# A change to a kernel

A Trainium2 kernel in raw Bass. Each change is traced through the code before it is run; then its result is given, and at the end why.

## The inputs

From the reference program:

~~~python
D_MODEL = 2048
BATCH = 1
SEQ = 512
DEPTH = 1
MIX_W = D_MODEL
ATT_W = MIX_W // 2
HEAD_DIM = 128
N_ATT_HEADS = ATT_W // HEAD_DIM
CONV_W = MIX_W // 4
CONV_TAPS = 3
POOL_W = MIX_W - ATT_W - CONV_W
POOL_WINDOWS = (2, 4, 8, 16)
POOL_GROUP = POOL_W // len(POOL_WINDOWS)
Q_BLOCK = 128
LN_EPS = 1e-5
DEEPNORM_ALPHA = (2 * DEPTH) ** 0.25
DEEPNORM_BETA = (8 * DEPTH) ** -0.25
IN_WIDTHS = (ATT_W, ATT_W, ATT_W, ATT_W, N_ATT_HEADS,
             CONV_W, CONV_W, CONV_W, CONV_W, POOL_W, POOL_W)
IN_W = sum(IN_WIDTHS)
IN_SPLITS = tuple(sum(IN_WIDTHS[:i + 1]) for i in range(len(IN_WIDTHS) - 1))
CHUNK = 64
D_MIX = D_MODEL
ATTN_WIDTH = D_MIX // 2
SSD_WIDTH = D_MIX - ATTN_WIDTH
ATTN_HEAD_DIM = 128
ATTN_Q_HEADS = ATTN_WIDTH // ATTN_HEAD_DIM
ATTN_KV_HEADS = 2
ROPE_THETA = 500000.0
ROPE_PARTIAL_DIV = 4
IDX_HEADS = 16
IDX_HEAD_DIM = 64
IDX_TOPK_MAX = 256
SSD_HEAD_DIM = 64
SSD_HEADS = SSD_WIDTH // SSD_HEAD_DIM
SSD_GROUPS = 4
SSD_STATE = 128
SSD_CONV = 4
def setup_inputs(seed=0):
    out = dict(first_inputs(seed))
    for name, value in second_inputs(seed + 1).items():
        if name != "x":
            out[name + "_2"] = value
    return out
def setup_inputs(seed=0):
    import zlib
    import numpy as np
    out = dict(_drawn_inputs(seed))
    spreads = {}
    factors = {'pool_scale': 4.027, 'conv_b_2': 8.0, 'd_skip_2': 2.692, 'ln_b_2': 5.569}
    for name, (base, spread) in spreads.items():
        noise = np.random.default_rng([zlib.crc32(name.encode()), seed]).standard_normal(out[name].shape)
        drawn = base * np.exp(spread * noise) if base else spread * noise
        out[name] = __import__('jax').numpy.asarray(drawn.astype(out[name].dtype))
    for name, factor in factors.items():
        out[name] = (out[name] * factor).astype(out[name].dtype)
    return out
~~~

## The kernel

This version passes the check below. Parts that the changes do not touch are left out, as marked.

~~~python
from contextlib import ExitStack, contextmanager
import concourse.bass as bass
from concourse import mybir
import numpy as np
P = 128
S = 512
D = 2048
QB = S // P
KT = D // P
UNIT = 1024
UK = UNIT // P
HEADS = 8
SSD_HEADS = 16
# ... lines 14 to 22 left out
T_HEAD1 = 1
T_CONV = T_HEAD1 + 4 * HEADS
T_POOL = T_CONV + 4 * 4
T_BACK1 = T_POOL + 2 * 4
T_MISC = T_BACK1 + 16
T_SSD = T_MISC + 1
# ... lines 29 to 31 left out
T_BACK2 = T_HEAD2 + 2 * HEADS
# ... lines 33 to 37 left out
BACK_TILES = 16
X_CUTS = [(0, 2), (2, 4), (4, 8), (8, 12), (12, KT)]
PC = {}
# ... lines 41 to 45 left out
class Steps:
    def __init__(self, eng, sem):
        self.eng, self.sem, self.n, self.off = eng, sem, 0, 0
    def __call__(self, ins):
        ins.then_inc(self.sem, 1)
# ... lines 51 to 53 left out
    def loop(self, start, end, per):
        n0 = self.n
        with self.eng.Fori(start, end) as i:
            self.off = (i - start) * per
            yield i
            assert self.n - n0 == per, (self.n - n0, per)
        self.off = 0
        self.n = n0 + per * (end - start)
def at(i, n=1):
# ... lines 63 to 74 stand in the diff
        def sem(name):
            return ctx.enter_context(nc.semaphore(name))
        planes_hi = sb("planes_hi", [P, KT, S], fp32r)
# ... lines 78 to 90 left out
        bias = sb("bias", [P, QB, S])
        probs = sb("probs", [P, QB, S])
        probsT = sb("probsT", [P, QB, S])
        wide = sb("wide", [P, D])
        rope_q = sb("rope_q", [P, 2, S])
        ident = sb("ident", [P, P])
        upper = sb("upper", [P, P])
        last_row = sb("last_row", [P, P])
        ones = sb("ones", [P, P])
        par = sb("par", [P, NPAR])
        cumT = sb("cumT", [SSD_HEADS, S])
        cumN = sb("cumN", [P, QB, 16])
        dtN = sb("dtN", [P, QB, 16])
        wN = sb("wN", [P, QB, 16])
        ecumN = sb("ecumN", [P, QB, 16])
        widxN = sb("widxN", [P, QB, 16])
        chunk_decay = sb("chunk_decay", [P, QB, 16])
# ... lines 108 to 112 left out
        rstd = sb("rstd", [P, QB, 2])
        top8 = sb("top8", [P, QB, 8])
# ... lines 115 to 121 stand in the diff
        gamma1 = [kT[:, 0, :], kT[:, 1, :], rope_q[:, 0, :], rope_q[:, 1, :]]
        beta1 = [vN[:, 0, :, :].rearrange("p j n -> p (j n)"), vN[:, 1, :, :].rearrange("p j n -> p (j n)"), qT, vT]
# ... lines 124 to 130 left out
        def row(r):
# ... lines 132 to 136 left out
        XBC = [probs, feats]
        Z = [[probsT[:, 0, :], probsT[:, 1, :]], [feats[:, 4, :], feats[:, 5, :]]]
        LB = [tmp[:, :], probsT[:, 2, :]]
        EB = [probsT[:, 3, :], qT[:, :]]
# ... lines 141 to 143 left out
        banks = [ctx.enter_context(nc.psum_tensor(f"bank{i}", [P, S], fp32)) for i in range(8)]
        ACC, B, O, M = banks[0:2], banks[2:6], banks[6], banks[7]
        SETS = [B, [ACC[1], ACC[0], O, M]]
        BACK_SETS = [SETS, SETS[::-1]]
        TURNED = [B, B, [O, M, B[0], B[1]], [B[2], B[3], O, M]]
        SCORES = [[B[1], B[2], B[3]], [B[0], O, M]]
        raw_loaded = [sem(f"raw_loaded{s}") for s in range(4)]
        hi_ready, lo_ready, unit_used = sem("hi_ready"), sem("lo_ready"), sem("unit_used")
# ... lines 152 to 157 left out
        consts, waits_passed = sem("consts"), sem("waits_passed")
        plane_hi, planes_ready = sem("plane_hi"), sem("planes_ready")
# ... lines 160 to 166 stand in the diff
        gate_exp, feat_done = sem("gate_exp"), sem("feat_done")
        v_turned, v_ready = sem("v_turned"), sem("v_ready")
# ... lines 169 to 173 left out
        rest_normed, rows_summed = sem("rest_normed"), sem("rows_summed")
        rows_turned, rows_stored = sem("rows_turned"), sem("rows_stored")
        rest_scaled, act_scaled, bank_scaled = sem("rest_scaled"), sem("act_scaled"), sem("bank_scaled")
        ln1_loaded = [sem(f"ln1_loaded{db}") for db in range(4)]
        prep_turn, prep_turned = sem("prep_turn"), sem("prep_turned")
        prep_ready, decay_spread = sem("prep_ready"), sem("decay_spread")
        idx_roped, idx_scored, idx_summed = sem("idx_roped"), sem("idx_scored"), sem("idx_summed")
        relu_done = sem("relu_done")
        keys_found, keys_taken = sem("keys_found"), sem("keys_taken")
        k_roped, q_roped = sem("k_roped"), sem("q_roped")
# ... lines 184 to 248 left out
        def _(pe):
            def mm(o, a, b, start=True, stop=True):
                return nc.tensor.matmul(o, a, b, start=start, stop=stop)
# ... lines 252 to 254 left out
            def project_first():
                pe.wait_ge(first_ready, 2)
                for e in range(KT):
# ... lines 258 to 264 left out
                    if k == UK - 1:
                        fg_last.then_inc(unit_used, 1)
# ... lines 267 to 269 left out
                last.then_inc(unit_used, 2)
            def project(tile, acc_before, planes_cut=None, between=None):
                m, p = tile
                if acc_before is not None:
                    pe.wait_ge(acc_taken, acc_before)
                for u in range(2):
                    s = 2 * p + u
                    pe.wait_ge(lo_ready, 4 * m + s - 3)
                    for k in range(UK):
                        e = u * UK + k
                        if planes_cut is not None:
                            pe.wait_ge(planes_ready, planes_cut(e))
                        hi, lo = w_hi[:, s, P * k:P * k + P], w_lo[:, s, P * k:P * k + P]
                        mm(ACC[p][:, :], hi, planes_hi[:, e, :], e == 0, False)
                        mm(ACC[p][:, :], hi, planes_lo[:, e, :], False, False)
                        last = mm(ACC[p][:, :], lo, planes_hi[:, e, :], False, e == KT - 1)
# ... lines 286 to 309 stand in the diff
                    n = P * (i + 1)
                    mm(B[i][:, 0:n], qT[:, P * i:n], kT[:, g, 0:n]).then_inc(scores_done, 1)
# ... lines 312 to 317 left out
            def head_pv(a, g, dst=O):
                pe.wait_ge(probsT_ready, a + 1)
                for j in range(QB):
                    last = mm(dst[:, P * j:S], vN[:, g, j, :], probsT[:, j, P * j:S], j == 0, j == QB - 1)
                last.then_inc(pv_done, 1)
            def turn_v(dst, src):
# ... lines 324 to 341 stand in the diff
                pe.wait_ge(cum_ready, 1)
                for i in range(QB):
                    last = turn(O[:, 8 * i:8 * i + 8], cumT[0:HEADS, P * i:P * i + P])
                last.then_inc(cum_turned, 1)
# ... lines 346 to 352 stand in the diff
                attn_start1(a)
                project(tile_at(T_HEAD1, 4 * h), first - 1)
                project(tile_at(T_HEAD1, 4 * h + 1), first)
# ... lines 356 to 362 stand in the diff
            project(tile_at(T_CONV, 1), T_CONV)
# ... lines 364 to 371 left out
            def pool_window(g):
                pe.wait_ge(pool_in, 4 - g)
                mm(O[:, :], poolw[:, g, :], tmp[:, :]).then_inc(pool_done, 1)
# ... lines 375 to 379 left out
            def back_products(blk, db, n, s, k, r):
                e, rows, o = BACK_ORDER[blk][n], slice(P * r, P * r + P), BACK_SETS[blk][db % 2][r][:, :]
# ... lines 382 to 417 left out
            def turn_rows(r):
# ... lines 419 to 424 left out
                for b in range(4):
                    if r == 1:
                        pe.wait_ge(planes_ready, 32 + b + 1)
                    if r == 2 and b >= 2:
                        pe.wait_ge(planes_ready, 32 + 4 + b - 1)
                    if r == 3:
                        pe.wait_ge(planes_ready, 32 + 4 + b + 3)
                    for k in range(4):
                        last = turn(TURNED[r][b][:, P * k:P * k + P], feats[:, 4 * r + b, P * k:P * k + P])
                    last.then_inc(rows_turned, 1)
            project_back(0, T_BACK1, {0: lambda: pool_window(0)},
# ... lines 436 to 450 stand in the diff
                        last = turn(M[:, c:c + 16], src[:, P * i:P * i + P])
                last.then_inc(prep_turned, 1)
            def spread_decay():
                pe.wait_ge(prep_ready, 1)
                mm(O[:, 0:64], last_row[:, :], ecumN[:, :, :].rearrange("p c h -> p (c h)")).then_inc(decay_spread, 1)
            def idx_scores(t):
                pe.wait_ge(idx_roped, t + 1)
                for i in range(1, QB):
# ... lines 459 to 461 left out
                    for half in range(2):
# ... lines 463 to 465 left out
                        mm(SCORES[half][i - 1][:, 0:n], QI[t][lanes, P * i:n], k_idx[lanes, 0:n]).then_inc(idx_scored, 1)
            def ssd_tile(n):
                project(tile_at(T_SSD, n), T_SSD + n - SK - 1)
            def ssd_turn(g):
                xbc = XBC[g % 2]
                pe.wait_ge(silu_done, 6 * g + 4)
                for c in range(QB):
                    chunk = slice(P * c, P * c + P)
                    last = mm(B[0][:, chunk], xbc[:, 0, chunk], xbc[:, 1, chunk])
                last.then_inc(ssd_mm, 1)
                for src, dst in ((0, B[3]), (2, O), (3, M)):
# ... lines 477 to 482 left out
            def ssd_states(g):
                pe.wait_ge(ssd_vec, VEC_STEPS * g + 3)
                for c in range(QB - 1):
                    dst = (B[3] if c < 2 else O)[:, 256 * (c % 2):256 * (c % 2) + 256]
                    last = mm(dst, vT[:, P * c:P * c + P], states[:, c, :])
                last.then_inc(ssd_mm, 1)
            def ssd_spread(g, r):
                pe.wait_ge(ssd_vec, VEC_STEPS * g + (4, 6, 10, 13)[r])
                mm([M, O][r % 2][:, :], ones[0:SSD_HEADS, :], gT[0:SSD_HEADS, :]).then_inc(ssd_mm, 1)
            def ssd_head(g, r):
                pe.wait_ge(ssd_vec, VEC_STEPS * g + (10, 13, 15, 16)[r])
                lanes = slice(64 * (r % 2), 64 * (r % 2) + 64)
                dst, L, E = B[1 + r // 2], LB[r % 2], EB[r % 2]
# ... lines 496 to 501 left out
            def ssd_squares(g):
                pe.wait_ge(ssd_vec, VEC_STEPS * g + 17)
                mm(M[:, :], ones[:, :], LB[0], True, False)
                mm(M[:, :], ones[:, :], LB[1], False, True).then_inc(ssd_mm, 1)
            for it in range(GROUPS + 1):
# ... lines 507 to 510 left out
                    ssd_squares(g - 1)
# ... lines 512 to 529 stand in the diff
                if g >= 0:
# ... lines 531 to 546 left out
            pe.wait_ge(acc_taken, T_KV + 4 - SK)
# ... lines 548 to 569 left out
        def _(act):
            step = Steps(act, act_steps)
            def signal(ins, s, value):
                ins.then_inc(s, 1)
                act.wait_ge(s, value)
# ... lines 575 to 577 left out
            def round_unit(m, s):
                act.wait_ge(unit_used, 4 * m + s - 3)
                act.wait_ge(raw_loaded[s], 16 * m if s < 2 else 16 * (m + 1))
                signal(nc.scalar.activation(w_hi[:, s, :], raw[:, s, :], ACT.Copy), hi_ready, 4 * m + s - 3)
            def turn_round(tile, end=False):
                m, p = tile
                if not end:
                    for u in range(2):
                        round_unit(m + 1, 2 * p + u)
            def take(tile, dst, count):
                m, p = tile
                act.wait_ge(unit_used, 4 * m + 2 * p + 2)
# ... lines 590 to 592 left out
            def head_exps(a):
                for i in range(QB):
                    n = P * (i + 1)
                    act.wait_ge(logits_ready, 4 * a + i + 1)
# ... lines 597 to 604 stand in the diff
            signal(nc.scalar.activation(fg_w[:, :, 0:HEADS], fg_raw, ACT.Copy), first_hi, 1)
            for c, (k0, k1) in enumerate(X_CUTS):
# ... lines 607 to 617 left out
            act.wait_ge(unit_used, 2)
            signal(nc.scalar.activation(xs, M[0:HEADS, :], ACT.Identity,
                                        bias=par[0:HEADS, PC["b_f"]:PC["b_f"] + 1]), acc_taken, 1)
            act.wait_ge(fg_turn, 1)
            step(nc.scalar.activation(ls, ls, ACT.Exp))
            signal(nc.scalar.activation(ls, ls, ACT.Ln, bias=1.0), fg_turn, 2)
            for j, dst in enumerate((qT[:, :], kT[:, 0, :], vT[:, :], gT[:, :])):
# ... lines 625 to 634 stand in the diff
                    if j == 3:
                        act.wait_ge(feat_done, h)
# ... lines 637 to 639 left out
            def conv_tiles(j):
                for k, dst in enumerate((qT[:, :], kT[:, 0, :], vT[:, :], gT[:, :])):
                    t = tile_at(T_CONV, k, j, 4)
                    turn_round(t)
                    if k == 0:
                        act.wait_ge(feat_done, HEADS + j)
                    take(t, dst, T_CONV + 4 * j + k + 1)
                exp_gate(HEADS + j + 1)
            for k, dst in enumerate((qT[:, :], kT[:, 0, :], vT[:, :], gT[:, :])):
                t = tile_at(T_CONV, k)
                turn_round(t)
                if k == 3:
                    act.wait_ge(feat_done, HEADS)
                take(t, dst, T_CONV + k + 1)
            exp_gate(HEADS + 1)
            act.wait_ge(feat_done, HEADS)
# ... lines 656 to 658 left out
            for n in range(4):
                for k, dst in enumerate((gT[:, :], padded[:, 16:16 + S])):
# ... lines 661 to 666 stand in the diff
                    if k == 0:
                        exp_gate(HEADS + 4 + n + 1)
# ... lines 669 to 675 stand in the diff
                        act.wait_ge(feat_done, 16 * (blk + 1))
                    cut_hi(BACK_ORDER[blk][n], 16 + 32 * blk + n + 1)
# ... lines 678 to 687 left out
                if blk:
                    for db in range(4):
                        cols = slice(S * db, S * db + S)
                        act.dma_start(gamma1[db][:, :], ln1[0:1, cols].to_broadcast([P, S])).then_inc(ln1_loaded[db], 16)
                        act.dma_start(beta1[db][:, :], ln1[1:2, cols].to_broadcast([P, S])).then_inc(ln1_loaded[db], 16)
                    act.dma_start(gamma, ln2[0:1, :].to_broadcast([P, D])).then_inc(ln_loaded, 16)
                    act.dma_start(beta, ln2[1:2, :].to_broadcast([P, D])).then_inc(ln_loaded, 16)
# ... lines 695 to 716 left out
                            .then_inc(rows_stored, 16)
# ... lines 718 to 733 stand in the diff
                def store_z(r):
                    act.wait_ge(rest_scaled, r + 1)
                    act.dma_start(h_rows[P * r:P * r + P, :], row(r)).then_inc(rows_stored, 16)
# ... lines 737 to 753 left out
                else:
                    for r in range(QB):
                        root(r)
                        scale_rows(r, norm_part(r, 0))
# ... lines 758 to 770 stand in the diff
            signal(nc.scalar.activation(R[1], R[1], ACT.Ln, bias=1.0), prep_turn, 2)
# ... lines 772 to 774 left out
            def ssd_tile(it, k):
# ... lines 776 to 780 left out
                if it == GROUPS:
                    if k == 0:
                        act.wait_ge(feat_done, 16 + 2 * (it - 1))
# ... lines 784 to 832 left out
            act.wait_ge(feat_done, 16 + 2 * GROUPS)
# ... lines 834 to 851 left out
            t = tile_at(T_HEAD2, 1)
# ... lines 853 to 870 stand in the diff
            step = Steps(dve, dve_steps)
            def signal(ins, s, value):
                ins.then_inc(s, 1)
                dve.wait_ge(s, value)
            def stt(o, a, scalar, b, op0, op1):
                return V.scalar_tensor_tensor(out=o, in0=a, scalar=scalar, in1=b, op0=op0, op1=op1)
            def waited():
                dve.sem_inc(waits_passed, 1)
            def col(name, i=0):
                return par[:, at(PC[name] + i)]
# ... lines 881 to 883 left out
            def cut_lo(k, value):
                dve.wait_ge(plane_hi, value)
                signal(V.tensor_sub(planes_lo[:, k, :], feats[:, k, :], planes_hi[:, k, :].bitcast(fp32)),
                       planes_ready, value)
# ... lines 888 to 901 stand in the diff
                    dve.wait_ge(scores_done, 4 * a + i + 1)
                    step(stt(probs[:, i, 0:n], B[i][:, 0:n], -SCALE, bias[:, i, 0:n], MULT, ADD))
# ... lines 904 to 908 left out
            def head_scale(a):
                for i in range(QB):
                    n = P * (i + 1)
                    dve.wait_ge(probs_ready, 4 * a + i + 1)
                    step(V.reciprocal(rinv[:, i:i + 1], rowsum[:, i:i + 1]))
                    signal(V.tensor_scalar(probs[:, i, 0:n], probs[:, i, 0:n], rinv[:, i:i + 1], None, MULT),
                           probs_scaled, 4 * a + i + 1)
            def head_take_turned(a):
                dve.wait_ge(probs_turned, a + 1)
                for j in range(QB):
                    ins = V.tensor_copy(probsT[:, j, P * j:S], B[j][:, P * j:S])
# ... lines 920 to 923 left out
            def head_finish(a, tile, count, src=O):
                dve.wait_ge(pv_done, a + 1)
                signal(V.tensor_mul(feats[:, at(tile), :].rearrange("p a n -> p (a n)"), src[:, :], gate[:, :]),
                       feat_done, count)
# ... lines 928 to 946 left out
            dve.wait_ge(unit_used, 2)
# ... lines 948 to 954 left out
            step(stt(xs, xs, 0.0, ls, MIN, SUB))
# ... lines 956 to 962 stand in the diff
                logit_bias(a)
                head_softmax(a)
                head_gate(a + 1)
# ... lines 966 to 972 stand in the diff
            head_softmax(a)
# ... lines 974 to 993 left out
            for n, g in enumerate((3, 2, 1, 0)):
# ... lines 995 to 1001 stand in the diff
                    dst = bufs[lev % 2]
                    sh = 1 << lev
                    step(V.tensor_add(dst[:, 16:16 + S], src[:, 16:16 + S], src[:, 16 - sh:16 - sh + S]))
                    src = dst
# ... lines 1006 to 1017 stand in the diff
                               MULT, ADD), rows_taken, 16 * blk + 4 * db + r + 1)
# ... lines 1019 to 1033 left out
                def row_done(r):
                    if r < QB - 1:
                        dve.wait_ge(rows_summed, (QB - 1) * blk + r + 1)
                    else:
                        dve.wait_ge(unit_used, 2 * (first + 16))
                    take_rows(3, r)
                    signal(V.bn_aggr(mv[:, r, :], stats[:, r, :, :]), var_ready, 4 * blk + r + 1)
                def scale_rest(r):
# ... lines 1042 to 1053 stand in the diff
                        dve.wait_ge(plane_hi, n)
                        signal(V.tensor_sub(planes_lo[:, 4 * b:4 * b + 4, P * r:P * r + P],
# ... lines 1056 to 1058 left out
                def finish_resid(db):
                    dve.wait_ge(resid_loaded[db % 2], 16 * (2 * blk + db // 2 + 1))
# ... lines 1061 to 1065 left out
                for db in range(3):
                    finish_resid(db)
                    dve.wait_ge(unit_used, 2 * (first + 4 * db + 4))
# ... lines 1069 to 1099 left out
            SK = BACK_TILES
            def rope(dst, src, lanes, table, mask, ins_signal, value, scratch):
# ... lines 1102 to 1105 left out
                ins = V.tensor_add(dst[0:lanes, :], dst[0:lanes, :], scratch[0:lanes, :])
                if ins_signal is None:
                    step(ins)
                else:
# ... lines 1110 to 1116 stand in the diff
            signal(stt(R[1], R[0], -1.0, R[0], MULT, MIN), prep_turn, 1)
            step(V.tensor_copy(R[3], gT[96:112, :]))
# ... lines 1119 to 1127 left out
            for c in range(QB):
                chunk, end = slice(P * c, P * c + P), P * c + P - 1
                ins = V.tensor_scalar(R[1][:, chunk], cumT[:, chunk], -1.0, cumT[:, end:end + 1], MULT, ADD)
                if c < QB - 1:
                    step(ins)
                else:
# ... lines 1134 to 1146 stand in the diff
            def silu_tile(n):
                it, k = divmod(n, 6)
                dve.wait_ge(acc_taken, T_SSD - SK + n + 1)
                if it == GROUPS:
                    rope(QI[k], QI[k], P, rope_i, swap8, idx_roped, k + 1, padded[:, 16:16 + S])
                    return
                if k < 4:
                    dst = XBC[it % 2][:, k, :]
                    ch = 4 * it + k
                    step(V.tensor_scalar(dst, padded[:, 16:16 + S], col("conv_w2", 4 * ch + 3), col("conv_b2", ch), MULT, ADD))
                    for c in (2, 1, 0):
                        ins = stt(dst, padded[:, 13 + c:13 + c + S], col("conv_w2", 4 * ch + c), dst, MULT, ADD)
# ... lines 1159 to 1162 left out
                else:
                    dst = Z[it % 2][k - 4]
# ... lines 1165 to 1167 left out
            def ssd_rows(g):
# ... lines 1169 to 1171 left out
                for t, src in ((0, O), (1, M)):
                    dve.wait_ge(ssd_mm, mm0 + 3 + t)
                    for col_of, dst in ((dtN, xdt), (wN, states)):
                        for h in range(2):
                            d = dst[:, :, P * t + 64 * h:P * t + 64 * h + 64]
                            x = src[:, :].rearrange("p (c f) -> p c f", c=QB)[:, :, 64 * h:64 * h + 64]
                            ins = V.tensor_mul(d, x, col_of[:, :, at(4 * g + 2 * t + h)].to_broadcast([P, QB, 64]))
# ... lines 1179 to 1185 left out
            def segments(g, r, value):
                for c in range(QB):
                    chunk = slice(P * c, P * c + P)
                    ins = stt(LB[r % 2][:, chunk], [M, O][r % 2][:, chunk], cumN[:, c, at(4 * g + r)], upper[:, :], SUB, ADD)
# ... lines 1190 to 1193 left out
            def operands(g, r, value):
                dve.wait_ge(ssd_exp, EXP_STEPS * g + 2 * r + 2)
                L, E = LB[r % 2], EB[r % 2]
# ... lines 1197 to 1210 left out
            def ssd_gated(g):
                dve.wait_ge(ssd_mm, MM_STEPS * g + 13)
                for t in range(2):
# ... lines 1214 to 1216 left out
                    ins = V.tensor_mul(sq, z, z)
# ... lines 1218 to 1226 left out
            for it in range(GROUPS + 1):
# ... lines 1228 to 1251 left out
                if it == 1:
                    dve.wait_ge(rope_i_loaded, 16)
                    rope(k_idx, k_idx, 64, rope_i, swap8, None, 0, bias[:, 0, :])
# ... lines 1255 to 1267 stand in the diff
                    operands(g, 2, 15)
# ... lines 1269 to 1273 left out
            def sum_scores(t):
                for i in range(1, QB):
                    for half in range(2):
# ... lines 1277 to 1280 left out
                        if t == 0 and half == 0:
                            ins = V.tensor_scalar(bias[:, i, 0:w], relu, wi, None, MULT)
                        else:
                            ins = stt(bias[:, i, 0:w], relu, wi, bias[:, i, 0:w], MULT, ADD)
# ... lines 1285 to 1294 left out
            for r in range(TOPK // 8):
                for i in range(1, QB):
# ... lines 1297 to 1299 left out
                    V.max(top8[:, i, :], bias[:, i, 0:n]).then_inc(keys_found, 1)
                for i in range(1, QB):
                    n = P * (i + 1)
                    dve.wait_ge(keys_found, 3 * r + i)
                    V.match_replace(bias[:, i, 0:n], top8[:, i, :], bias[:, i, 0:n], TAKEN).then_inc(keys_taken, 1)
# ... lines 1305 to 1311 left out
            dve.wait_ge(acc_taken, T_KV - SK + 2)
            rope(kT[:, 0, :], kT[:, 0, :], P, rope_q, swap16, None, 0, padded[:, 16:16 + S])
            rope(kT[:, 1, :], kT[:, 1, :], P, rope_q, swap16, k_roped, 1, padded[:, 16:16 + S])
            def rope_head(h):
# ... lines 1316 to 1339 stand in the diff
def rope_table(rows, cols):
    rot = cols // 4
    half = rot // 2
# ... lines 1343 to 1423 left out
~~~

## The check

Each version is built for the chip and then run in the instruction-level simulator with its race detector on. The run must end, and the outputs must be finite and agree with the reference within bounds. A version can fail by a data race, a semaphore race, a deadlock, NaN or inf, wrong values, a read of memory that it has not written, or a refusal by the build. The simulator fills memory that was never written with NaN and refuses most reads of bytes that still belong to an earlier tile.

## Change 1, to the kernel above

~~~diff
--- before.py
+++ after.py
@@ -63,12 +63,14 @@
     return bass.ds(i, n)
 def tile_at(first, n, i=0, per=0):
     return (first + n) // 2 + i * (per // 2), (first + n) % 2
-BACK_ORDER = [list(range(12)) + [15, 14, 13, 12], list(range(8, 16)) + list(range(8))]
+BACK_ORDER = [list(range(12)) + [15, 14, 13, 12], list(range(4)) + list(range(8, 16)) + list(range(4, 8))]
+EARLY = 4
 def block_kernel(nc, x_t, x_rows, w_fg, stream, params, pool_w, ln1, ln2, rope_idx, rope_qk, out):
     fp32, fp32r = mybir.dt.float32, mybir.dt.float32r
     ACT, ALU, AX = mybir.ActivationFunctionType, mybir.AluOpType, mybir.AxisListType.X
     MULT, ADD, SUB, MIN, MAX = ALU.mult, ALU.add, ALU.subtract, ALU.min, ALU.max
     h_rows = nc.dram_tensor("h_rows", [S, D], fp32, kind="Internal").ap()
+    cum_dram = nc.dram_tensor("cum_dram", [HEADS, S], fp32, kind="Internal").ap()
     with ExitStack() as ctx:
         def sb(name, shape, dt=fp32):
             return ctx.enter_context(nc.sbuf_tensor(name, shape, dt))
@@ -115,7 +117,7 @@
         ea = sb("ea", [SSD_HEADS, 1])
         sqrt_table = sb("sqrt_table", [P, 1])
         causal = rope_q[:, 1, :]
-        cum_row = rope_q[0:SSD_HEADS, 0, :]
+        cum_rows = rope_q[:, 0, :]
         poolw = probsT[:, 0, :].rearrange("p (g d) -> p g d", g=4)
         gamma = probsT[:, :, :].rearrange("p a b -> p (a b)")
         beta = wide[:, :]
@@ -160,7 +162,7 @@
         act_steps, dve_steps, pool_steps = sem("act_steps"), sem("dve_steps"), sem("pool_steps")
         fg_turn = sem("fg_turn")
         cum_ready, cum_turned = sem("cum_ready"), sem("cum_turned")
-        cum_row_ready, cum_spread = sem("cum_row_ready"), sem("cum_spread")
+        cum_stored, cum_loaded = sem("cum_stored"), sem("cum_loaded")
         scores_done, logits_ready = sem("scores_done"), sem("logits_ready")
         probs_ready, probs_scaled = sem("probs_ready"), sem("probs_scaled")
         probs_turned, probsT_ready, pv_done = sem("probs_turned"), sem("probsT_ready"), sem("pv_done")
@@ -286,24 +288,24 @@
                     last.then_inc(unit_used, 1)
                     if u == 0 and between is not None:
                         between()
-            def project_half(tile, half, acc_before=None):
+            def project_part(tile, row, rows, acc_before=None):
                 m, p = tile
                 if acc_before is not None:
                     pe.wait_ge(acc_taken, acc_before)
-                tokens = slice(256 * half, 256 * half + 256)
+                tokens = slice(P * row, P * (row + rows))
                 for u in range(2):
                     s = 2 * p + u
-                    if half == 0:
+                    if row == 0:
                         pe.wait_ge(lo_ready, 4 * m + s - 3)
                     for k in range(UK):
                         e = u * UK + k
                         if e % 4 == 0:
-                            pe.wait_ge(planes_ready, 32 + 4 * (2 * half + 1) + e // 4 + 1)
+                            pe.wait_ge(planes_ready, 32 + 4 * (row + rows - 1) + e // 4 + 1)
                         hi, lo = w_hi[:, s, P * k:P * k + P], w_lo[:, s, P * k:P * k + P]
                         mm(ACC[p][:, tokens], hi, planes_hi[:, e, tokens], e == 0, False)
                         mm(ACC[p][:, tokens], hi, planes_lo[:, e, tokens], False, False)
                         last = mm(ACC[p][:, tokens], lo, planes_hi[:, e, tokens], False, e == KT - 1)
-                    if half == 1:
+                    if row + rows == QB:
                         last.then_inc(unit_used, 1)
             def head_scores(g):
                 for i in range(QB):
@@ -324,18 +326,16 @@
                 for j in range(QB):
                     last = turn(dst[:, P * j:P * j + P], src[:, P * j:P * j + P])
                 last.then_inc(v_turned, 1)
-            def turn_and_spread(h):
+            def turn_head_v(h):
                 pe.wait_ge(acc_taken, T_HEAD1 + 4 * h + 3)
                 turn_v(M, vT)
-                pe.wait_ge(cum_row_ready, h + 1)
-                if h:
-                    pe.wait_ge(feat_done, h)
-                mm(O[:, :], ones[0:HEADS, :], cum_row[0:HEADS, :]).then_inc(cum_spread, 1)
             def attn_start1(a):
                 pe.wait_ge(acc_taken, T_HEAD1 + 4 * a + 2)
                 head_scores(0)
             def attn_pv1(a):
                 pe.wait_ge(v_ready, a + 1)
+                if a:
+                    pe.wait_ge(feat_done, a)
                 head_pv(a, 0)
             pe.wait_ge(consts, 1)
             def turn_cum():
@@ -346,7 +346,7 @@
             project_first()
             project(tile_at(T_HEAD1, 1), None)
             project(tile_at(T_HEAD1, 2), 2, between=turn_cum)
-            project(tile_at(T_HEAD1, 3), 3, between=lambda: turn_and_spread(0))
+            project(tile_at(T_HEAD1, 3), 3, between=lambda: turn_head_v(0))
             for h in range(1, HEADS):
                 a = h - 1
                 first = T_HEAD1 + 4 * h
@@ -356,7 +356,7 @@
                 head_turn(a)
                 project(tile_at(T_HEAD1, 4 * h + 2), first + 1)
                 attn_pv1(a)
-                project(tile_at(T_HEAD1, 4 * h + 3), first + 2, between=lambda: turn_and_spread(h))
+                project(tile_at(T_HEAD1, 4 * h + 3), first + 2, between=lambda: turn_head_v(h))
             a = HEADS - 1
             attn_start1(a)
             project(tile_at(T_CONV, 0), T_CONV - 1)
@@ -436,15 +436,17 @@
                          {(2, 0): lambda: turn_rows(0), (3, 2): lambda: turn_rows(1)})
             SK = BACK_TILES
             pe.wait_ge(rows_taken, 14)
-            project_half(tile_at(T_MISC, 0), 0, T_MISC - SK - 1)
+            project_part(tile_at(T_MISC, 0), 0, 1, T_MISC - SK - 1)
             turn_rows(2)
-            project_half(tile_at(T_SSD, 0), 0)
+            project_part(tile_at(T_SSD, 0), 0, 1)
+            project_part(tile_at(T_MISC, 0), 1, 1)
             turn_rows(3)
-            project_half(tile_at(T_MISC, 0), 1)
-            project_half(tile_at(T_SSD, 0), 1)
+            project_part(tile_at(T_SSD, 0), 1, 1)
+            project_part(tile_at(T_MISC, 0), 2, 2)
+            project_part(tile_at(T_SSD, 0), 2, 2)
             def prepare():
                 pe.wait_ge(prep_turn, 5)
-                srcs = [cumT[:, :]] + [probs[0:SSD_HEADS, k, :] for k in range(4)]
+                srcs = [cumT[:, :]] + [bias[0:SSD_HEADS, k, :] for k in range(4)]
                 for k, src in enumerate(srcs):
                     for i in range(QB):
                         c = 64 * k + 16 * i
@@ -512,18 +514,18 @@
                 if g >= 0:
                     ssd_turn(g)
                 ssd_tile(6 * it + 1)
-                if g < 0:
-                    prepare()
-                else:
+                if g >= 0:
                     ssd_states(g)
                     ssd_spread(g, 0)
                 ssd_tile(6 * it + 2)
                 if g < 0:
-                    spread_decay()
+                    prepare()
                 else:
                     ssd_spread(g, 1)
                 ssd_tile(6 * it + 3)
-                if g >= 0:
+                if g < 0:
+                    spread_decay()
+                else:
                     ssd_head(g, 0)
                     ssd_spread(g, 2)
                 ssd_tile(6 * it + 4)
@@ -597,8 +599,15 @@
                     signal(nc.scalar.activation(probs[:, i, 0:n], probs[:, i, 0:n], ACT.Exp, bias=nmax[:, i:i + 1],
                                                 scale=-1.0, accum_out=rowsum[:, i:i + 1]),
                            probs_ready, 4 * a + i + 1)
+            def load_cum_row(a):
+                act.dma_start(cum_rows, cum_dram[a:a + 1, :].to_broadcast([P, S])).then_inc(cum_loaded, 16)
             def cut_hi(k, value):
                 signal(nc.scalar.activation(planes_hi[:, k, :], feats[:, k, :], ACT.Copy), plane_hi, value)
+            def cut_early(blk, first):
+                act.wait_ge(unit_used, 2 * first - 1)
+                act.wait_ge(feat_done, 24 * blk + EARLY)
+                for n in range(EARLY):
+                    cut_hi(BACK_ORDER[blk][n], 16 + 32 * blk + n + 1)
             act.dma_start(par[:, :], params).then_inc(par_loaded, 16)
             act.wait_ge(fg_zeroed, 1)
             act.wait_ge(fg_loaded, 16)
@@ -625,10 +634,16 @@
                 t = tile_at(T_HEAD1, j)
                 turn_round(t)
                 take(t, dst, T_HEAD1 + j + 1)
-            act.wait_ge(cum_ready, 1)
+                if j == 1:
+                    act.wait_ge(cum_ready, 1)
+                    act.dma_start(cum_dram, cumT[0:HEADS, :]).then_inc(cum_stored, 16)
+                if j == 2:
+                    act.wait_ge(cum_stored, 16)
+                    load_cum_row(0)
             exp_gate(1)
-            with step.loop(1, HEADS, 0) as h:
+            for h in range(1, HEADS):
                 head_exps(h - 1)
+                load_cum_row(h)
                 for j, dst in enumerate((qT[:, :], kT[:, 0, :], vT[:, :], gT[:, :])):
                     t = tile_at(T_HEAD1, j, h, 4)
                     turn_round(t)
@@ -661,6 +676,8 @@
                     t = tile_at(T_POOL, 2 * n + k)
                     if 2 * n + k < 7:
                         turn_round(t)
+                    else:
+                        cut_early(0, T_BACK1)
                     if k == 0:
                         act.wait_ge(feat_done, HEADS + 4 + n)
                     take(t, dst, T_POOL + 2 * n + k + 1)
@@ -669,7 +686,7 @@
             def back_and_norm(blk, first, rows_in, after_cut):
                 act.wait_ge(unit_used, 2 * first)
                 act.wait_ge(feat_done, 16 * blk + 15)
-                for n in range(KT):
+                for n in range(EARLY, KT):
                     if n == KT - 1:
                         turn_round(tile_at(first, 0))
                         turn_round(tile_at(first, 1))
@@ -718,16 +735,16 @@
                 def cut_turned(r):
                     for b in range(4):
                         n, bank = 4 * r + b + 1, TURNED[r][b]
-                        if b < 2:
+                        if b < 3:
                             act.wait_ge(rows_turned, n)
                             for k in range(4):
                                 cols, e = bank[:, P * k:P * k + P], 4 * b + k
                                 ins = nc.scalar.activation(cols, cols, ACT.Identity,
                                                            bias=par[:, PC["ln1_b"] + e:PC["ln1_b"] + e + 1],
                                                            scale=par[:, PC["ln1_g"] + e:PC["ln1_g"] + e + 1])
-                            signal(ins, act_scaled, 2 * r + b + 1)
+                            signal(ins, act_scaled, 3 * r + b + 1)
                         else:
-                            act.wait_ge(bank_scaled, 2 * r + b - 1)
+                            act.wait_ge(bank_scaled, r + 1)
                         signal(nc.scalar.activation(
                             planes_hi[:, 4 * b:4 * b + 4, P * r:P * r + P],
                             bank[:, :].rearrange("p (k n) -> p k n", k=4), ACT.Copy), plane_hi, 32 + n)
@@ -758,13 +775,13 @@
                         if r:
                             store_rows(r - 1)
                     store_rows(QB - 1)
-            back_and_norm(0, T_BACK1, x_rows, {1: lambda: turn_round(tile_at(T_POOL, 7))})
+            back_and_norm(0, T_BACK1, x_rows, {EARLY: lambda: turn_round(tile_at(T_POOL, 7))})
             SK = BACK_TILES
             act.wait_ge(planes_ready, 48)
             act.dma_start(rope_q[:, :, :], rope_qk).then_inc(rope_q_loaded, 16)
             turn_round(tile_at(T_MISC, 0))
             take(tile_at(T_MISC, 0), gT[:, :], T_MISC - SK + 1)
-            R = [probs[0:SSD_HEADS, k, :] for k in range(4)]
+            R = [bias[0:SSD_HEADS, k, :] for k in range(4)]
             act.wait_ge(prep_turn, 1)
             step(nc.scalar.activation(ea[:, :], par[0:SSD_HEADS, PC["a_log"]:PC["a_log"] + 1], ACT.Exp))
             step(nc.scalar.activation(R[1], R[1], ACT.Exp))
@@ -853,18 +870,26 @@
             turn_round(t)
             take(t, gT[:, :], T_HEAD2 - SK + 2)
             exp_gate(17)
-            with step.loop(1, HEADS, 0) as h:
+            def head_tiles2(h):
                 head_exps(HEADS + h - 1)
                 t = tile_at(T_HEAD2, 0, h, 2)
                 turn_round(t)
                 act.wait_ge(q_roped, h)
                 take(t, tmp[:, :], T_HEAD2 - SK + 2 * h + 1)
                 t = tile_at(T_HEAD2, 1, h, 2)
-                turn_round(t)
+                if isinstance(h, int):
+                    round_unit(t[0] + 1, 2 * t[1])
+                    cut_early(1, T_BACK2)
+                    round_unit(t[0] + 1, 2 * t[1] + 1)
+                else:
+                    turn_round(t)
                 act.wait_ge(feat_done, 16 + 2 * GROUPS + h)
                 take(t, gT[:, :], T_HEAD2 - SK + 2 * h + 2)
                 exp_gate(17 + h)
-            back_and_norm(1, T_BACK2, h_rows, {3: lambda: head_exps(2 * HEADS - 1)})
+            with step.loop(1, HEADS - 1, 0) as h:
+                head_tiles2(h)
+            head_tiles2(HEADS - 1)
+            back_and_norm(1, T_BACK2, h_rows, {EARLY + 1: lambda: head_exps(2 * HEADS - 1)})
         @block.vector
         def _(dve):
             V = nc.vector
@@ -888,14 +913,11 @@
             def cut_back(blk, start, end):
                 for n in range(start, end):
                     cut_lo(BACK_ORDER[blk][n], 16 + 32 * blk + n + 1)
-            def pick_cum_row(a):
-                signal(V.tensor_scalar(cum_row[0:HEADS, :], cumT[0:HEADS, :], ident[0:HEADS, at(a)], None, MULT),
-                       cum_row_ready, a + 1)
             def logit_bias(a):
-                dve.wait_ge(cum_spread, a + 1)
+                dve.wait_ge(cum_loaded, 16 * (a + 1))
                 for i in range(QB):
                     n = P * (i + 1)
-                    step(stt(bias[:, i, 0:n], O[:, 0:n], cumN[:, i, at(a)], causal[:, S - n:S], SUB, ADD))
+                    step(stt(bias[:, i, 0:n], cum_rows[:, 0:n], cumN[:, i, at(a)], causal[:, S - n:S], SUB, ADD))
             def head_softmax(a):
                 for i in range(QB):
                     n = P * (i + 1)
@@ -956,7 +978,6 @@
             signal(V.tensor_tensor_scan(cumT[0:HEADS, :], probs[0:HEADS, 0, :], xs, 0.0, MULT, ADD), cum_ready, 1)
             dve.wait_ge(cum_turned, 1)
             step(V.tensor_copy(cumN[:, :, 0:HEADS], O[:, 0:32].rearrange("p (i h) -> p i h", i=QB)))
-            pick_cum_row(0)
             take_v(0, 1)
             with step.loop(1, HEADS, 18) as h:
                 a = h - 1
@@ -966,7 +987,6 @@
                 head_scale(a)
                 head_take_turned(a)
                 head_finish(a, a, a + 1)
-                pick_cum_row(h)
                 take_v(0, h + 1)
             a = HEADS - 1
             logit_bias(a)
@@ -995,7 +1015,7 @@
                 w = 2 << g
                 head_gate(HEADS + 4 + n + 1)
                 if g == 0:
-                    cut_back(0, 0, 2)
+                    cut_back(0, 0, EARLY)
                 dve.wait_ge(acc_taken, T_POOL + 2 * n + 2)
                 src = padded
                 for lev in range(g + 1):
@@ -1006,12 +1026,10 @@
                 step(stt(tmp[:, :], src[:, 16:16 + S], 1.0 / w, padded[:, 16:16 + S], MULT, SUB))
                 step(V.tensor_mul(tmp[:, 0:w - 1], src[:, 16:16 + w - 1], par[:, PC["inv_count"]:PC["inv_count"] + w - 1]))
                 signal(V.tensor_sub(tmp[:, 0:w - 1], tmp[:, 0:w - 1], padded[:, 16:16 + w - 1]), pool_in, n + 1)
-                if g == 0:
-                    cut_back(0, 2, 4)
                 dve.wait_ge(pool_done, n + 1)
                 signal(stt(feats[:, 12 + g, :], O[:, :], col("pool_scale", g), gate[:, :], MULT, MULT),
                        feat_done, 12 + n + 1)
-            cut_back(0, 4, KT)
+            cut_back(0, EARLY, KT)
             def back_and_norm(blk, first):
                 def take_rows(db, r):
                     signal(stt(feats[:, 4 * r + db, :], resid[db % 2][:, r, :], ALPHA, BACK_SETS[blk][db % 2][r][:, :],
@@ -1042,12 +1060,11 @@
                     part = half_row(r, 1)
                     signal(V.tensor_scalar(part, part, rstd[:, r, 0:1], rstd[:, r, 1:2], MULT, ADD), rest_scaled, r + 1)
                 def scale_turned(r):
-                    for b in (2, 3):
-                        dve.wait_ge(rows_turned, 4 * r + b + 1)
-                        for k in range(4):
-                            cols, e = TURNED[r][b][:, P * k:P * k + P], 4 * b + k
-                            ins = V.tensor_scalar(cols, cols, col("ln1_g", e), col("ln1_b", e), MULT, ADD)
-                        signal(ins, bank_scaled, 2 * r + b - 1)
+                    dve.wait_ge(rows_turned, 4 * r + 4)
+                    for k in range(4):
+                        cols, e = TURNED[r][3][:, P * k:P * k + P], 12 + k
+                        ins = V.tensor_scalar(cols, cols, col("ln1_g", e), col("ln1_b", e), MULT, ADD)
+                    signal(ins, bank_scaled, r + 1)
                 def cut_turned(r):
                     for b in range(4):
                         n = 32 + 4 * r + b + 1
@@ -1110,7 +1127,7 @@
                     signal(ins, ins_signal, value)
             swap8 = [i + 8 if i < 8 else i - 8 if i < 16 else i for i in range(32)]
             swap16 = [(i + 16) % 32 for i in range(32)]
-            R = [probs[0:SSD_HEADS, k, :] for k in range(4)]
+            R = [bias[0:SSD_HEADS, k, :] for k in range(4)]
             dve.wait_ge(acc_taken, T_MISC - SK + 1)
             step(V.tensor_copy(R[0], gT[64:80, :]))
             step(V.tensor_scalar(R[0], R[0], par[0:SSD_HEADS, PC["dt_bias"]:PC["dt_bias"] + 1], None, ADD))
@@ -1134,13 +1151,14 @@
                     signal(ins, prep_turn, 3)
             dve.wait_ge(prep_turn, 4)
             signal(V.tensor_mul(R[1], R[1], R[0]), prep_turn, 5)
-            dve.wait_ge(prep_turned, 1)
-            for k, dst in enumerate((cumN, dtN, wN, ecumN, widxN)):
-                ins = V.tensor_copy(dst[:, :, :], M[:, 64 * k:64 * k + 64].rearrange("p (c h) -> p c h", c=QB))
-                if k < 4:
-                    step(ins)
-                else:
-                    signal(ins, prep_ready, 1)
+            def take_prepared():
+                dve.wait_ge(prep_turned, 1)
+                for k, dst in enumerate((cumN, dtN, wN, ecumN, widxN)):
+                    ins = V.tensor_copy(dst[:, :, :], M[:, 64 * k:64 * k + 64].rearrange("p (c h) -> p c h", c=QB))
+                    if k < 4:
+                        step(ins)
+                    else:
+                        signal(ins, prep_ready, 1)
             def take_decay():
                 dve.wait_ge(decay_spread, 1)
                 step(V.tensor_copy(chunk_decay[:, :, :], O[:, 0:64].rearrange("p (c h) -> p c h", c=QB)))
@@ -1255,13 +1273,15 @@
                     step(V.tensor_copy(k_idx[64:128, :], k_idx[0:64, :]))
                 silu_tile(6 * it + 2)
                 if it == 0:
-                    take_decay()
+                    take_prepared()
                 if it >= 1:
                     dve.wait_ge(ssd_mm, MM_STEPS * g + 9)
                     pick_row(g, 3, 11)
                     segments(g, 2, 12)
                     operands(g, 1, 13)
                 silu_tile(6 * it + 3)
+                if it == 0:
+                    take_decay()
                 if it >= 1:
                     dve.wait_ge(ssd_mm, MM_STEPS * g + 11)
                     segments(g, 3, 14)
@@ -1316,24 +1336,29 @@
                 dve.wait_ge(acc_taken, T_HEAD2 - SK + 2 * h + 1)
                 rope(qT, tmp, P, rope_q, swap16, q_roped, h + 1, padded[:, 16:16 + S])
             rope_head(0)
-            with step.loop(1, HEADS, 17) as h:
+            def head2(h):
                 a = HEADS + h - 1
                 head_softmax(a)
                 head_gate(16 + h)
                 head_scale(a)
                 head_take_turned(a)
                 rope_head(h)
-                head_finish(a, h - 1, 24 + h)
+            with step.loop(1, HEADS - 1, 17) as h:
+                head2(h)
+                head_finish(HEADS + h - 1, h - 1, 24 + h)
+            head2(HEADS - 1)
+            cut_back(1, 0, EARLY)
+            head_finish(2 * HEADS - 2, HEADS - 2, 23 + HEADS)
             a = 2 * HEADS - 1
-            cut_back(1, 0, 2)
+            cut_back(1, EARLY, 5)
             head_softmax(a)
-            cut_back(1, 2, 4)
+            cut_back(1, 5, 6)
+            head_scale(a)
+            cut_back(1, 6, 7)
             head_gate(24)
-            cut_back(1, 4, 5)
-            head_scale(a)
-            cut_back(1, 5, 7)
+            cut_back(1, 7, 8)
             head_take_turned(a)
-            cut_back(1, 7, 9)
+            cut_back(1, 8, 9)
             head_finish(a, HEADS - 1, 32, B[0])
             cut_back(1, 9, KT)
             back_and_norm(1, T_BACK2)
~~~

### Trace

1. The hunks, in order.
- `BACK_ORDER[1]` becomes 0–3, 8–15, 4–7. `EARLY = 4` and DRAM tensor `cum_dram` [8, 512] are new.
- `cum_row` (16 partitions of `rope_q[:, 0, :]`) becomes `cum_rows` (128 partitions). Semaphores `cum_stored`, `cum_loaded` replace `cum_row_ready`, `cum_spread`.
- `project_half` becomes `project_part` with 128-token rows. `turn_head_v` loses the spread into `O`; `attn_pv1` gains a `feat_done` wait.
- PE order of MISC/SSD parts changes. `prepare` and `spread_decay` move one SSD tile later, and R moves from `probs` to `bias`.
- ACT gains `load_cum_row` and `cut_early`; its first head loop is unrolled and its second is peeled.
- `cut_turned` on ACT scales three banks; DVE `scale_turned` scales one.
- DVE drops `pick_cum_row`, reorders `cut_back`, delays `take_prepared`/`take_decay`, and peels the last head.

2. Cum store and first load. DVE ends the scan with `signal(..., cum_ready, 1)`. ACT waits for it after j = 1, stores `cumT[0:HEADS, :]`, waits `cum_stored` 16 after j = 2, then loads row 0. The Trainium skill, on DMA, says that a DMA reading what an earlier DMA wrote needs the first one's full completion count; that wait is there. Could the earlier `cum_ready` wait block? PE's tile 2 already holds `turn_cum` in `between`, which waits for `cum_ready`, and tiles 0 and 1 do not need ACT to go further. Source [1, 512] broadcast to [128, 512] is the form the `ln1` loads use, and 512 floats match the destination.

3. Reloading `cum_rows`. `load_cum_row(h)` follows `head_exps(h - 1)`, which waits `logits_ready` up to 4h. Those come from `head_softmax(h - 1)`, after all four `step(...)` of `logit_bias(h - 1)`. So the readers finished. First trip: load 1 brings the count to 32, and `logit_bias(1)` waits 16*2 = 32. Middle trip h = 4: 80 is awaited for a = 4. Last: load 7 gives 128, and a = 7 after the loop waits 128. Load h is issued only after DVE passed wait 16*h, so no two loads share the count in flight. Values: the old matmul put `cumT[a]` on every partition; the DMA does the same. `causal` is row 1 of `rope_q`, outside the destination. The later whole `rope_q` load is after `planes_ready` 48, far after the last read.

4. Removed PE waits. `O` was guarded by `feat_done` h in the spread. Now pv of head a waits `feat_done` a, and `head_finish(a - 1, ...)` signals exactly a after reading `O`. For a = 0 the earlier user is `turn_cum`; DVE copies `O` to `cumN` under `step` before `take_v(0, 1)`, and `attn_pv1` waits `v_ready` 1. `M`: `turn_v` for h follows pv(h - 1), which waited `v_ready` h. The tail after `attn_start1(7)` lies in left-out lines 364 to 371; its pv call is not visible. The DVE loop still passes the constant 18, since `pick_cum_row` used `signal`, which leaves `step.n` alone.

5. `project_part`. Suspicion: does start on row 1 of a bank destroy row 0? The skill's PSUM page says `first_mm` clears bits, not data, over the bank. Row 0 of a bank has stopped at e = 15 before row 1 of that bank starts; MISC and SSD have opposite parity, so different `ACC` banks. No open group loses bits. Tokens 0–127, 128–255, 256–511 cover each tile. `unit_used` goes up only at 2 + 2 == 4, MISC first, then SSD, as the old order did.

6. Plane waits and turns. Row 0 waits 33..36, row 1 waits 37..40, rows 2–3 wait 45..48. `turn_rows(2)` needs at most 38 and precedes the row 1 part. `turn_rows(3)` needs 39..42; 41 and 42 come from cutting r = 2, whose turns are already issued. No cycle. `ACC` is free at the start: `rows_taken` 14 covers db = 3, r = 0 and 1, which are `ACC[1]` and `ACC[0]`.

7. `cut_turned`. ACT scales b = 0..2 with `act_scaled` 3r + b + 1 (1..12) and takes b = 3 after `bank_scaled` r + 1. DVE signals r + 1 after `rows_turned` 4r + 4. The last wait of the old DVE code was also 4r + 4, so its greatest dependence is unchanged. Within one row r, ACT scaling and DVE scaling are on different banks; DVE's subtraction follows `plane_hi`.

8. `cut_early(0, 57)`. It waits `unit_used` 113. Tile t ends at 2t + 2, so 113 means the first unit of tile 56 is finished: planes e = 0..7. Writes go to 0..3; the running second unit reads 8..15. `feat_done` 4 covers heads 0–3. Could PE need ACT here? Tile 56's weights were rounded at pool tile 5's `turn_round`, and its `ACC` predecessor was taken earlier. DVE's `cut_back(0, 0, EARLY)` needs `gate_exp` from k = 0, already given, and `plane_hi` 17..20. `turn_round(tile_at(T_POOL, 7))` moves to n = 4; of PE it needs only tile 56 finished.

9. `cut_early(1, T_BACK2)`. The new order makes 0..3 first, again inside e = 0..7, and `feat_done` 28 is `head_finish` with h = 4. `round_unit(m + 1, 2p)` waits 4m + 2p + 1 = 2*T_BACK2 - 1, the same value. `h` is the int 7 there. DVE does `head2(7)`, whose `rope_head(7)` needs only the `tmp` take made before `cut_early`; then cuts 49..52; then `feat_done` 31. ACT's next wait is 31 before n = 4, so it follows. The loop's 17 is kept, as `head_finish` only signals.

10. The tail. ACT cuts n = 4 and 5, runs `head_exps(15)` at n = 5, then goes on. DVE cuts 4, softmaxes, cuts 5, then scales: `probs_ready` comes after ACT's n = 5, whose `signal` needs no DVE. By `head_take_turned` 8 planes are ready where 7 were; by `head_finish` 9 as before. PE hooks in left-out lines thus meet no fewer planes. ACT's `feat_done` 32 is before plane 7, the last in order.

11. Delayed prep. In it = 0 PE runs tile 2, `prepare`, tile 3, `spread_decay`; DVE runs `silu_tile(2)`, `take_prepared`, `silu_tile(3)`, `take_decay`. `prepare` waits `prep_turn` 5, given before the loop; `spread_decay` waits `prep_ready`. No circle. `probs` is now written by `silu_tile` before `prepare`, and R is in `bias`, so the inputs survive. `bias[:, 0, :]` is scratch only at it = 1, after `prep_turned`. `M` and `O` were last cut at 48, which PE awaited. Whether another name aliases `bias` then is in left-out lines 124 to 130; the printed users do not collide.

12. Weighing. No fault was found. The riskiest new access is the early overwrite of planes 0–3 while a projection still runs; `act.wait_ge(unit_used, 2 * first - 1)` closes it, and `head_exps(h - 1)` closes the reload of `cum_rows`. The remaining doubt is the hidden aliases of `bias` and the hidden host packing for `BACK_ORDER`. The forecast is a pass.

Verdict before the run: it passes the check (chance of passing: 80 in 100).

### Result

The version failed with a data race.

~~~text
PsumBankConflict: PSUM bank conflict (core 0): PE WRITE(bank6) and the earlier DVE READ(bank6) both use PSUM bank 6, partitions 0-31, and nothing orders them: the earlier instruction is DVE instruction #482 and engine PE is only synchronized with DVE instructions through #481.
Prior Instruction I-10786 : DVE TensorCopy wait:S[decay_spread]>=1 out=[dt.float32@chunk_decay_set:[[64, 128], [1, 64]]] in=[dt.float32@bank6_set:[[512, 128], [1, 64]]]  update:S[dve_steps]++1
Current Instruction I-4543 :  PE Matmult out=[dt.float32@bank6_set:[[512, 128], [1, 128]]] in=[dt.float32@ident_set:[[128, 128], [1, 128]], dt.float32@probs_set+1024:[[2048, 128], [1, 128]]] start_tensor_calc=True stop_tensor_calc=True is_transpose=True tile_size=(128, 128) tile_position=(0, 0) 
~~~

## Trying a fix

A PE transpose writes bank6, which is `O`, while DVE #482, the copy in `take_decay` waiting `decay_spread` 1, may still read it; PE knows DVE only through #481. The source probs_set+1024 is `probs[:, 2, :]`, so the writer is `ssd_turn(0)` with src 2 and dst `O`, in it = 1. Its printed wait is `silu_done` 4, for tiles 0 to 3. Change 1 moved `take_decay()` behind `silu_tile(6 * it + 3)`, so that count can be reached before the copy, whose `step` reaches only `dve_steps`. Before, the copy preceded `silu_tile(3)` and was covered. The copy must again precede that tile on DVE; a new semaphore would also do, but the order needs none. `take_prepared`, which reads `M`, already stands before `silu_tile(3)` and needs no mending.

~~~diff
--- before.py
+++ after.py
@@ -1280,7 +1280,7 @@
                     segments(g, 2, 12)
                     operands(g, 1, 13)
-                silu_tile(6 * it + 3)
                 if it == 0:
                     take_decay()
+                silu_tile(6 * it + 3)
                 if it >= 1:
                     dve.wait_ge(ssd_mm, MM_STEPS * g + 11)
~~~

With `take_decay` before `silu_tile(3)`, `silu_done` 4 again follows the read of `O`. The new risk is a circle: DVE now waits for `decay_spread`, which PE gives after projecting tile 3. That projection waits for the take of tile 1, and `spread_decay` waits for `prep_ready`, given by `take_prepared`; neither needs `silu_tile(3)`. Weight rounding in left-out lines likely needs no later DVE work. A second fault hidden behind this one remains possible. Chance of passing: 86 in 100.

The patched version passed the check.

The run confirms that moving `take_decay()` ahead of `silu_tile(6 * it + 3)` removes the conflict and builds no deadlock; the patched version was not run on a chip. It cures the fault. The try's "was covered" rests on the left-out lines that raise `silu_done`. Given up is a small part of the change: DVE now waits for `decay_spread` before tile 3's work. A PE wait in `ssd_turn(0)` on a count raised by the copy would keep that order.

## Why change 1 failed

The deciding rule is in the message (same bank, nothing orders them) and in the Trainium skill's PSUM page: PE writes and DVE reads on one bank and quadrant are not arbitrated, and raise `PSUM_COLLISION` when simultaneous. Before the change, DVE's program order protected the copy: it stood ahead of tile 3's work. The lines that raise `silu_done` are left out, but the patch restores only that order and passes, so a signal that follows tile 3's work does reach PE before the write. Whether the two accesses would meet in time on a chip was not run.

The trace in hindsight. Step 11 went wrong. It asked who had used the banks before: "`M` and `O` were last cut at 48, which PE awaited", and found "No circle", which is true but rules out only a deadlock. It never asked who writes `O` after the moved read.

The printed code raised the question. The next PE writer of `O` is `ssd_turn(0)`, and its printed wait had to be tested against the copy's new place on DVE. The same test on `M` closes, as the patched version's pass bears out.

Step 12 ranked the early plane overwrite and the `cum_rows` reload as riskiest and so passed over the moved PSUM reader. The recounts of those two in steps 8 and 3 (113 for `cut_early`, 32 and 128 for `cum_loaded`) hold.

To carry over. When a PSUM read moves later past an instruction whose signal the bank's next writer waits on, recheck that the signal still covers the read; checking the bank's earlier users is not enough.
